# Sample-path retention attention regrouped by head pairs: masked query table, state matmuls, PSUM layout and evacuation, plus placement of the sample row norm

A Trainium2 kernel in raw Bass, reviewed for correctness before it was run.

## The reference

~~~python
import jax, jax.numpy as jnp
from jax import lax
import numpy as np
D_MODEL = 1024
BATCH = 1
SEQ = 512
DEPTH = 2
DEC_BATCH = 8
DEC_SEQ = 4
PAST_LEN = 4096
PAGE_SIZE = 128
MIX_WIDTH = D_MODEL
HEAD_DIM = 64
A_HEADS = 4
A_WIDTH = A_HEADS * HEAD_DIM
A_CHUNK = 128
B_GROUPS = 4
B_WIDTH = MIX_WIDTH // 4
CONV_W = 3
C_HEADS = 8
C_WIDTH = C_HEADS * HEAD_DIM
RET_CHUNK = 128
ROPE_BASE = 10000.0
D_FF = -(-8 * D_MODEL // (3 * 256)) * 256
IN_COLS = 2 * A_WIDTH + 3 * B_WIDTH + 4 * C_WIDTH
EPS = 1e-6
kernel_name = 'hybrid_gmlp_shortconv_retention_step'
def rmsnorm(x, g):
    xf = x.astype(jnp.float32)
    y = xf * lax.rsqrt(jnp.mean(xf * xf, -1, keepdims=True) + EPS)
    return (y * g.astype(jnp.float32)).astype(x.dtype)
def layernorm(x, g, b):
    xf = x.astype(jnp.float32)
    mu = jnp.mean(xf, -1, keepdims=True)
    xc = xf - mu
    y = xc * lax.rsqrt(jnp.mean(xc * xc, -1, keepdims=True) + EPS)
    return (y * g.astype(jnp.float32) + b.astype(jnp.float32)).astype(x.dtype)
def split_cols(p):
    sizes = [A_WIDTH] * 2 + [B_WIDTH] * 3 + [C_WIDTH] * 4
    offs, acc = [], 0
    for s in sizes[:-1]:
        acc += s
        offs.append(acc)
    return jnp.split(p, offs, axis=-1)
def chunk_mlp(u, v, w_s, b_s, ln_g, ln_b):
    bt, L, _ = u.shape
    n = min(A_CHUNK, L)
    vn = layernorm(v, ln_g, ln_b)
    vh = vn.reshape(bt, L // n, n, A_HEADS, HEAD_DIM)
    w = w_s[:, :n, :n] * jnp.tril(jnp.ones((n, n), w_s.dtype))
    mixed = jnp.einsum('hij,bcjhd->bcihd', w, vh) + jnp.transpose(b_s[:, :n])[None, None, :, :, None]
    return u * mixed.reshape(bt, L, A_WIDTH), vn.reshape(bt, L, A_HEADS, HEAD_DIM)
def short_conv(bg, cg, xb, conv_w, buf):
    L = xb.shape[1]
    z = cg * xb
    zp = jnp.concatenate([buf.astype(z.dtype), z], axis=1)
    y = zp[:, 0:L] * conv_w[0]
    for tap in range(1, CONV_W):
        y = y + zp[:, tap:tap + L] * conv_w[tap]
    return bg * y, zp[:, -(CONV_W - 1):]
def rope(x, pos):
    half = x.shape[-1] // 2
    inv = ROPE_BASE ** (-jnp.arange(half, dtype=jnp.float32) / half)
    ang = pos[:, None] * inv[None, :]
    cos = jnp.cos(ang)[None, :, None, :]
    sin = jnp.sin(ang)[None, :, None, :]
    x1, x2 = x[..., :half], x[..., half:]
    return jnp.concatenate([x1 * cos - x2 * sin, x2 * cos + x1 * sin], axis=-1)
def retention_scan(q, k, v, s0):
    bt, L, H, d = q.shape
    c = min(RET_CHUNK, L)
    n = L // c
    log_g = jnp.log(1.0 - 2.0 ** (-5.0 - jnp.arange(H, dtype=jnp.float32)))
    i = jnp.arange(c, dtype=jnp.float32)
    diff = i[:, None] - i[None, :]
    dmask = jnp.where(diff >= 0, jnp.exp(log_g[:, None, None] * jnp.maximum(diff, 0.0)), 0.0)
    q_dec = jnp.exp(log_g[None, :] * (i[:, None] + 1.0))
    k_dec = jnp.exp(log_g[None, :] * (c - 1.0 - i)[:, None])
    chunk_dec = jnp.exp(log_g * c)
    def to_chunks(t):
        return t.reshape(bt, n, c, H, d).transpose(1, 0, 2, 3, 4)
    def step(S, qkv):
        qc, kc, vc = qkv
        sc = jnp.einsum('bihd,bjhd->bhij', qc, kc) * dmask[None]
        o = jnp.einsum('bhij,bjhe->bihe', sc, vc) + jnp.einsum('bihd,bhde->bihe', qc * q_dec[None, :, :, None], S)
        S = chunk_dec[None, :, None, None] * S + jnp.einsum('bjhd,bjhe->bhde', kc * k_dec[None, :, :, None], vc)
        return S, o
    S, o = lax.scan(step, s0, (to_chunks(q), to_chunks(k), to_chunks(v)))
    return o.transpose(1, 0, 2, 3, 4).reshape(bt, L, H, d), S
def retention(q, k, v, g, s0, pos0):
    bt, L, _ = q.shape
    f32 = jnp.float32
    pos = jnp.arange(L, dtype=f32) + pos0
    qh = rope(q.astype(f32).reshape(bt, L, C_HEADS, HEAD_DIM), pos) * (HEAD_DIM ** -0.5)
    kh = rope(k.astype(f32).reshape(bt, L, C_HEADS, HEAD_DIM), pos)
    vh = v.astype(f32).reshape(bt, L, C_HEADS, HEAD_DIM)
    o, S = retention_scan(qh, kh, vh, s0.astype(f32))
    o = o * lax.rsqrt(jnp.mean(o * o, -1, keepdims=True) + EPS)
    out = o.reshape(bt, L, C_WIDTH) * jax.nn.silu(g.astype(f32))
    return out.astype(q.dtype), S
def layer(x, conv_buf, ret_s, pos0, w_in, w_out, w_s, b_s, ln_g, ln_b, conv_w,
          g_pre_mix, g_post_mix, g_pre_ffn, g_post_ffn, w_gate, w_up, w_down):
    h = rmsnorm(x, g_pre_mix)
    p = jnp.einsum('bld,dc->blc', h, w_in)
    a_u, a_v, b_b, b_c, b_x, c_q, c_k, c_v, c_g = split_cols(p)
    a_out, a_vrows = chunk_mlp(a_u, a_v, w_s, b_s, ln_g, ln_b)
    b_out, new_buf = short_conv(b_b, b_c, b_x, conv_w, conv_buf)
    c_out, new_s = retention(c_q, c_k, c_v, c_g, ret_s, pos0)
    m = jnp.einsum('blc,cd->bld', jnp.concatenate([a_out, b_out, c_out], axis=-1), w_out)
    x = x + rmsnorm(m, g_post_mix)
    h = rmsnorm(x, g_pre_ffn)
    f = jax.nn.silu(h @ w_gate) * (h @ w_up)
    x = x + rmsnorm(f @ w_down, g_post_ffn)
    return x, a_vrows, new_buf, new_s.astype(x.dtype)
def setup_inputs(seed: int = 0) -> dict:
    key = jax.random.key(seed)
    ks = jax.random.split(key, 24)
    nrm = jax.random.normal
    f32 = jnp.float32
    return {
        'x_prompt': nrm(ks[0], (BATCH, SEQ, D_MODEL), f32),
        'x_sample': nrm(ks[1], (DEC_BATCH, DEC_SEQ, D_MODEL), f32),
        'state_ret': nrm(ks[2], (DEPTH, DEC_BATCH, C_HEADS, HEAD_DIM, HEAD_DIM), f32),
        'state_conv': nrm(ks[3], (DEPTH, DEC_BATCH, CONV_W - 1, B_WIDTH), f32),
        'w_in': nrm(ks[4], (DEPTH, D_MODEL, IN_COLS), f32) * D_MODEL ** -0.5,
        'w_out': nrm(ks[5], (DEPTH, MIX_WIDTH, D_MODEL), f32) * MIX_WIDTH ** -0.5,
        'w_s': nrm(ks[6], (DEPTH, A_HEADS, A_CHUNK, A_CHUNK), f32) * A_CHUNK ** -0.5,
        'b_s': 1.0 + 0.1 * nrm(ks[7], (DEPTH, A_HEADS, A_CHUNK), f32),
        'ln_g': 1.0 + 0.05 * nrm(ks[8], (DEPTH, A_WIDTH), f32),
        'ln_b': 0.02 * nrm(ks[9], (DEPTH, A_WIDTH), f32),
        'conv_w': nrm(ks[10], (DEPTH, CONV_W, B_WIDTH), f32) * CONV_W ** -0.5,
        'g_pre_mix': 1.0 + 0.05 * nrm(ks[11], (DEPTH, D_MODEL), f32),
        'g_post_mix': 1.0 + 0.05 * nrm(ks[12], (DEPTH, D_MODEL), f32),
        'g_pre_ffn': 1.0 + 0.05 * nrm(ks[13], (DEPTH, D_MODEL), f32),
        'g_post_ffn': 1.0 + 0.05 * nrm(ks[14], (DEPTH, D_MODEL), f32),
        'w_gate': nrm(ks[15], (DEPTH, D_MODEL, D_FF), f32) * D_MODEL ** -0.5,
        'w_up': nrm(ks[16], (DEPTH, D_MODEL, D_FF), f32) * D_MODEL ** -0.5,
        'w_down': nrm(ks[17], (DEPTH, D_FF, D_MODEL), f32) * D_FF ** -0.5,
    }
def reference(x_prompt, x_sample, state_ret, state_conv, w_in, w_out, w_s, b_s, ln_g, ln_b, conv_w,
              g_pre_mix, g_post_mix, g_pre_ffn, g_post_ffn, w_gate, w_up, w_down):
    yp, ys = x_prompt, x_sample
    rp, rs, cp, cs, vs = [], [], [], [], []
    for l in range(DEPTH):
        params = (w_in[l], w_out[l], w_s[l], b_s[l], ln_g[l], ln_b[l], conv_w[l],
                  g_pre_mix[l], g_post_mix[l], g_pre_ffn[l], g_post_ffn[l],
                  w_gate[l], w_up[l], w_down[l])
        buf0 = jnp.zeros((yp.shape[0], CONV_W - 1, B_WIDTH), yp.dtype)
        s0 = jnp.zeros((yp.shape[0], C_HEADS, HEAD_DIM, HEAD_DIM), jnp.float32)
        yp, _, buf_p, s_p = layer(yp, buf0, s0, 0, *params)
        ys, v_s, buf_s, s_s = layer(ys, state_conv[l], state_ret[l], PAST_LEN, *params)
        rp.append(s_p)
        rs.append(s_s)
        cp.append(buf_p)
        cs.append(buf_s)
        vs.append(v_s)
    return (yp, ys, jnp.stack(rp), jnp.stack(rs), jnp.stack(cp), jnp.stack(cs), jnp.stack(vs))
_drawn_inputs = setup_inputs
def setup_inputs(seed=0):
    import zlib
    import numpy as np
    out = dict(_drawn_inputs(seed))
    spreads = {}
    factors = {'ln_b': 2.877}
    for name, (base, spread) in spreads.items():
        noise = np.random.default_rng([zlib.crc32(name.encode()), seed]).standard_normal(out[name].shape)
        drawn = base * np.exp(spread * noise) if base else spread * noise
        out[name] = __import__('jax').numpy.asarray(drawn.astype(out[name].dtype))
    for name, factor in factors.items():
        out[name] = (out[name] * factor).astype(out[name].dtype)
    return out
~~~

## The kernel before

This version passed the check below.

Parts that the change does not touch are left out, as marked.

~~~python
from contextlib import ExitStack
import numpy as np
import concourse.bass as bass
from concourse import mybir
F32 = mybir.dt.float32
F32R = mybir.dt.float32r
ACT = mybir.ActivationFunctionType
ALU = mybir.AluOpType
P = 128
DEPTH, D, FF = 2, 1024, 2816
SEQ, DB, DS = 512, 8, 4
NS = DB * DS
T = SEQ + NS
H2 = T // 2
CH = 128
NC = SEQ // CH
HEADS, HD, AHEADS = 8, 64, 4
HP = HEADS // 2
AW = BW = 256
INC = 3328
KT = D // P
FT = FF // P
EPS = 1e-6
K01, K23, V01, V23, Q01, Q23, AV, AU, BB, BC, BX, G01, G23 = range(13)
WIN_COLUMNS = [7, 8, 9, 10, 5, 6, 1, 0, 2, 3, 4, 11, 12]
N_WIN = 2 * len(WIN_COLUMNS)
N_WOUT = 8
N_FFN = 4 * (FF // 256)
DOWN = [(pair, sum(ks[:i]), nk)
        for pair, ks in enumerate(3 * [[4, 4, 4, 4, 4, 2]] + [[2, 2, 2, 2, 4, 4, 4, 2]])
        for i, nk in enumerate(ks)]
DOWN_TAIL = 3
N_DOWN = len(DOWN)
OUT0, FFN0, DOWN0 = N_WIN, N_WIN + N_WOUT, N_WIN + N_WOUT + N_FFN
UNITS = DOWN0 + N_DOWN
RING = 4
USES = [sum(1 for u in range(UNITS) if u % RING == s) for s in range(RING)]
LEAD = 2
TASKS_AFTER = {
    4: ["setup_weights"], 5: ["setup_rows"], 6: ["turn_k0", "turn_k1"], 7: ["turn_k2", "turn_k3"],
    8: ["turn_v0", "turn_v1"], 9: ["turn_v2"], 10: ["turn_v3"], 13: ["scores0"], 14: ["turn_av"],
    15: ["turn_av_s"], 16: ["chunk0"], 17: ["mix_tokens", "norm_o0"], 18: ["chunk1"],
    19: ["mix_tokens_s", "norm_o1"], 20: ["chunk2"], 21: ["norm_o2"], 22: ["chunk3"],
    23: ["attend_s", "norm_o3"], 24: ["norm_o4", "state_s0"], 25: ["state_s1"],
}
TASK = {name: n + 1 for n, name in enumerate(t for ts in TASKS_AFTER.values() for t in ts)}
OUT_ORDER = [(0, 0), (1, 0), (0, 1), (1, 1), (2, 0), (2, 1), (3, 0), (3, 1)]
BY_SCALAR, BY_VECTOR = [0, 1, 2, 3, 4, 6, 8], [5, 7, 9]
OUT_LAST = {2: 0, 3: 1, 5: 2, 7: 3}
G_PRE_MIX, G_POST_MIX, G_PRE_FFN, G_POST_FFN, CONV = 0, 8, 16, 24, 32
NPRM = 38
C_ID, C_BLK, C_CDEC, C_CDECS, C_KDEC, C_KDECS, C_BMASK, C_REP, C_SEL = 0, 128, 256, 260, 264, 272, 280, 288, 320
N_CONST = 576
T_DM, T_DMS, T_COS, T_SIN, T_QD, T_TRIL, T_TRILS = 0, 1024, 1280, 1824, 2368, 3008, 3136
N_TAB = 3168
def tables():
    f = np.float32
    log_g = np.log(1.0 - 2.0 ** (-5.0 - np.arange(HEADS)))
    scale = HD ** -0.5
    c = np.zeros((P, N_CONST), f)
    c[:, C_ID:C_ID + P] = np.eye(P)
    c[:, C_BLK:C_BLK + P] = np.kron(np.eye(2), np.full((HD, HD), 1.0 / HD))
    part_head = np.arange(P) // HD
    for hp in range(HP):
        c[:, C_CDEC + hp] = np.exp(log_g[2 * hp + part_head] * CH)
        c[:, C_CDECS + hp] = np.exp(log_g[2 * hp + part_head] * DS)
    j = np.arange(P)
    js = np.arange(NS)
    c[:, C_KDEC:C_KDEC + HEADS] = np.exp(log_g[None] * (CH - 1 - j)[:, None])
    c[:NS, C_KDECS:C_KDECS + HEADS] = np.exp(log_g[None] * (DS - 1 - js % DS)[:, None])
    c[:NS, C_BMASK:C_BMASK + DB] = js[:, None] // DS == np.arange(DB)[None]
    c[:DS, C_REP:C_REP + NS] = np.arange(DS)[:, None] == js[None] % DS
    for hp in range(2):
        for h in range(AHEADS):
            c[h, C_SEL + P * hp:C_SEL + P * (hp + 1)] = part_head + 2 * hp == h
    t = np.zeros((P, N_TAB), f)
    diff = j[None] - j[:, None]
    dm = np.where(diff[None] >= 0, np.exp(log_g[:, None, None] * np.maximum(diff, 0)[None]), 0) * scale
    order = sorted(range(HEADS), key=by_parity)
    t[:, T_DM:T_DM + 1024] = dm[order].transpose(1, 0, 2).reshape(P, -1)
    ds_ = js[None] - js[:, None]
    same = (js[None] // DS == js[:, None] // DS) & (ds_ >= 0)
    dms = np.where(same[None], np.exp(log_g[:, None, None] * np.maximum(ds_, 0)[None]), 0) * scale
    t[:NS, T_DMS:T_DMS + 256] = dms[order].transpose(1, 0, 2).reshape(NS, -1)
    half = HD // 2
    inv = (10000.0 ** (-np.arange(half) / half)).astype(f)
    pos = np.concatenate([np.arange(SEQ), np.tile(4096 + np.arange(DS), DB)]).astype(f)
    ang = (pos[None] * inv[j % half][:, None]).astype(f)
    sign = np.where((j // half) % 2 == 0, -1.0, 1.0)[:, None]
    t[:, T_COS:T_COS + T] = np.cos(ang)
    t[:, T_SIN:T_SIN + T] = np.sin(ang) * sign
    qi = np.concatenate([j, js % DS]) + 1.0
    for hp in range(HP):
        t[:, T_QD + 160 * hp:T_QD + 160 * (hp + 1)] = np.exp(log_g[2 * hp + part_head][:, None] * qi[None]) * scale
    t[:, T_TRIL:T_TRIL + P] = diff >= 0
    t[:NS, T_TRILS:T_TRILS + NS] = same
    return c, t
def by_parity(h):
    return 4 * (h % 2) + h // 2
class Signal:
    def __init__(self, sem, per_layer):
        self.sem, self.per, self.n = sem, per_layer, 0
    def at(self, layer, n):
        return layer * self.per + n
VEC_OWN = 37
class Own(Signal):
    def mark(self, ins):
        ins.then_inc(self.sem, 1)
        self.n += 1
        return self.n
def build(nc, x_prompt, x_sample, state_ret, state_conv, w_in, w_out, w_s, b_s, ln_g, ln_b, conv_w,
          g_pre_mix, g_post_mix, g_pre_ffn, g_post_ffn, w_gate, w_up, w_down, const, table,
          y_prompt, y_sample, ret_prompt, ret_sample, conv_prompt, conv_sample, chunkv_sample):
    ctx = ExitStack()
    with ctx:
        at = [(nc.sbuf_base + 31) // 32 * 32]
        def sb(name, shape, dt=F32, where=None):
            size = 4 * int(np.prod(shape[1:]))
            if where is None:
                where = at[0]
# ... lines 121 to 136 left out
        E = [sb(f"evac{i}", [P, 2, T]) for i in range(2)]
# ... lines 138 to 141 left out
        w_hi = [sb(f"w_hi{s}", [P, 4, 256], F32R) for s in range(RING)]
        w_lo = [sb(f"w_lo{s}", [P, 4, 256], F32R, place[f"w_raw{s}"]) for s in range(RING)]
        mix0 = at[0]
        f_hi = sb("f_hi", [P, FT, T], F32R)
        f_lo = sb("f_lo", [P, FT, T], F32R)
        ffn_end = at[0]
        at[0] = mix0
        tab = sb("tab", [P, N_TAB])
        v_tok = sb("v_tok", [P, NC + 1, 512])
        k_tok = sb("k_tok", [P, NC + 1, 512])
        qo = sb("qo", [P, HP, T])
        c_lo = sb("c_lo", [P, HP, T], F32R, place["qo"])
        kT = sb("kT", [P, HP, T])
        qd = sb("qd", [P, HP, CH], F32, place["r_post"])
        rn = sb("rn", [P, 2, HP, CH], F32, place["acc"])
        qds = sb("qds", [P, HP, NS])
        probs = sb("probs", [P, 2, HEADS, CH])
        ws_in = sb("ws_in", [P, AHEADS, CH], F32, place["probs"])
        vexp = sb("vexp", [NS, 4, DB, HD], F32, place["probs"])
        sg = sb("sg", [P, HP, T])
        c_hi = sb("c_hi", [P, HP, T], F32R, place["sg"])
        z_p = sb("z_p", [P, 2, SEQ + 2], F32, place["sg"])
        z_s = sb("z_s", [P, 2, DB, DS + 2], F32, place["sg"] + 4 * 2 * (SEQ + 2) + 16)
        a_u = sb("a_u", [P, 2, T])
        a_lo = sb("a_lo", [P, 2, T], F32R, place["a_u"])
        b_b = sb("b_b", [P, 2, T])
        b_lo = sb("b_lo", [P, 2, T], F32R, place["b_b"])
        ab_hi = sb("ab_hi", [P, 4, T], F32R)
        z_last = sb("z_last", [P, 2, 2 + 2 * DB])
        vn = sb("vn", [P, NC + 1, AW])
        ln_row = sb("ln_row", [1, 2, AW], F32, place["vn"])
        bs_row = sb("bs_row", [AHEADS, P], F32, place["vn"] + 2048)
        sc_in = sb("sc_in", [2 * DB, BW], F32, place["vn"] + 2560)
        st_p = sb("st_p", [P, HP, HD])
        st_s = sb("st_s", [P, HP, DB, HD])
        ws_t = sb("ws_t", [P, AHEADS, CH])
        z_rows = sb("z_rows", [2 + 2 * DB, BW], F32, place["ws_t"])
        ws_s = sb("ws_s", [NS, AHEADS, NS])
        bs = sb("bs", [P, 2, CH])
        ln = sb("ln", [P, 2, AW])
        probs_s = sb("probs_s", [NS, HEADS, NS], F32, place["ln"])
        bn = sb("bn", [P, NC + 1, 6])
        mv = sb("mv", [P, NC + 1, 2])
# ... lines 185 to 189 left out
        ps = ctx.enter_context(nc.psum_tensor("ps", [P, 8, 512], F32))
        def sem(name):
            return ctx.enter_context(nc.semaphore(name))
# ... lines 193 to 271 left out
        def pair_done(eng, layer, half, done, n, pos, more=0):
            if half == 0:
                eng.wait_ge(done.sem, done.at(layer, n))
            else:
                eng.wait_ge(w_used[pos % RING], USES[pos % RING] * layer + pos // RING + more + 2)
        def over(ap, shape):
            return ap.to_broadcast(shape)
        @block.sync
# ... lines 280 to 355 left out
        def _(pe):
# ... lines 357 to 393 left out
            def from_f(k):
                return f_hi[:, k, :], f_lo[:, k, :]
            def sum_squares(layer, squares, n, sums, bank, half):
                pe.wait_ge(squares.sem, squares.at(layer, n))
                for ct in range(2):
                    mm = pe.matmul(ps[:, bank, 0:H2], ones[:], acc[:, ct, cols(half)],
# ... lines 400 to 438 left out
            with pe.Fori(0, DEPTH) as l:
# ... lines 440 to 503 left out
                def attend(c):
# ... lines 505 to 513 left out
                    for h in range(HEADS):
                        rows = slice(HD * (h % 2), HD * (h % 2) + HD)
                        out = ps[rows, 6, P * (h // 2):P * (h // 2) + P]
                        pe.matmul(out, v_tok[:, c, HD * h:HD * h + HD], probs[:, c % 2, by_parity(h), :],
                                  start=True, stop=(c == 0))
                        if c:
                            pe.matmul(out, st_p[rows, h // 2, :], qd[rows, h // 2, :], start=False, stop=True)
                    for h in range(HEADS):
                        rows = slice(HD * (h % 2), HD * (h % 2) + HD)
                        mm = pe.matmul(ps[rows, 7, HD * (h // 2):HD * (h // 2) + HD],
                                       k_tok[:, c, HD * h:HD * h + HD], v_tok[:, c, HD * h:HD * h + HD],
                                       start=True, stop=True)
                    return mm
                def norm_o(c):
                    n = HP * CH if c < NC else HP * NS
                    after(o_squared, c + 1)
                    after(state_made, min(c + 1, NC))
                    if c == NC:
                        after(o_rooted, NC)
                    task_done(pe.matmul(ps[:, 7, 0:n], cst[:, C_BLK:C_BLK + P],
                                        rn[:, c % 2].rearrange("p q i -> p (q i)")[:, 0:n], start=True, stop=True))
                def scores_s():
                    for h in range(HEADS):
                        rows = slice(HD * (h % 2), HD * (h % 2) + HD)
                        mm = pe.matmul(ps[0:NS, 4 + h % 2, NS * (h // 2):NS * (h // 2) + NS], kT[rows, h // 2, SEQ:T],
                                       qo[rows, h // 2, SEQ:T], start=True, stop=True)
                    return mm
                def attend_s():
                    after(probs_made, 5)
                    after(o_made, 4)
                    for h in range(HEADS):
                        rows = slice(HD * (h % 2), HD * (h % 2) + HD)
                        base = NS * (h // 2)
                        pe.matmul(ps[rows, 6, base:base + NS], v_tok[0:NS, NC, HD * h:HD * h + HD],
                                  probs_s[:, by_parity(h), :], start=True, stop=False, skip_group_check=True)
                        for b in range(DB):
                            pe.matmul(ps[rows, 6, base + DS * b:base + DS * b + DS], st_s[rows, h // 2, b, :],
                                      qds[rows, h // 2, DS * b:DS * b + DS], start=False, stop=(b == DB - 1),
                                      skip_group_check=True)
                    after(z_last_made, 1)
                    after(probs_made, 5)
                    for ct in range(2):
                        tr = transpose(ps[0:2 + 2 * DB, 5, P * ct:P * ct + P], z_last[:, ct, :], ident)
                    task_done(tr)
                def state_s(r, banks):
                    after(values_spread, r + 1)
                    for i, hp in enumerate((2 * r, 2 * r + 1)):
                        for e in range(2):
                            h = 2 * hp + e
                            mm = pe.matmul(ps[HD * e:HD * e + HD, banks[i], 0:512],
                                           k_tok[0:NS, NC, HD * h:HD * h + HD],
                                           vexp[:, 2 * i + e].rearrange("p b e -> p (b e)"),
                                           start=True, stop=True)
                    task_done(mm)
                def mix_tokens():
                    after(probs_made, 2)
                    after(vn_made, 2)
                    for h in range(AHEADS):
                        for c in range(NC):
                            mm = pe.matmul(ps[HD * (h % 2):HD * (h % 2) + HD, 4 + h // 2, P * c:P * c + P],
                                           vn[:, c, HD * h:HD * h + HD], ws_t[:, h, :], start=True, stop=True)
                    task_done(mm)
                def mix_tokens_s():
                    after(probs_made, 3)
                    alone(pe)
                    for h in range(AHEADS):
                        mm = pe.matmul(ps[HD * (h % 2):HD * (h % 2) + HD, 4, NS * (h // 2):NS * (h // 2) + NS],
                                       vn[0:NS, NC, HD * h:HD * h + HD], ws_s[:, h, :], start=True, stop=True)
                    task_done(mm)
                def first_scores():
# ... lines 584 to 699 left out
        def _(act):
# ... lines 701 to 708 left out
            def split(layer, pos, more=0, nk=4):
                s = pos % RING
                act.wait_ge(w_landed[s], (USES[s] * layer + pos // RING + more + 1) * 16)
                act.activation(w_hi[s][:, 0:nk, :], w_raw[s][:, 0:nk, :], ACT.Copy).then_inc(w_hi_made[s], 1)
            for c in range(NC + 1):
                act.wait_ge(turned_in, c + 1)
# ... lines 715 to 719 left out
            with act.Fori(0, DEPTH) as l:
                def after(signal, n):
                    act.wait_ge(signal.sem, signal.at(l, n))
                def pre_half(norm, gain, half, updated, splits):
                    for pair in range(4):
                        updated(pair)
                        for ct in range(2):
                            k = 2 * pair + ct
                            act.activation(h_hi[:, k, cols(half)], x[:, k, cols(half)], ACT.Copy,
                                           scale=prm[:, gain + k:gain + k + 1]).then_inc(h_hi_made.sem, 1)
                        for pos in splits.get(pair, []) if half == 0 else []:
                            split(l, pos)
                        if half and pair >= 2:
                            act.wait_ge(pre_acc.sem, pre_acc.at(l, 6 * norm + pair - 1))
                        act.activation(square_room(half, pair), x[:, 2 * pair:2 * pair + 2, cols(half)],
                                       ACT.Square).then_inc(pre_sq.sem, 1)
                def root_table():
                    act.activation(spare[:], eps[:], ACT.Sqrt)
                def pre_root_half(norm, half):
                    act.wait_ge(pre_sum.sem, pre_sum.at(l, 2 * norm + half + 1))
                    act.activation(r_pre[:, 0, cols(half)], ps[:, 6 - 6 * half, 0:H2], ACT.Sqrt,
                                   bias=eps[:, 0:1], scale=1.0 / D).then_inc(pre_root.sem, 1)
                def post_half(norm, pair, gain, pos, half):
                    group = pair % 2
# ... lines 744 to 751 left out
                    for ct in range(2):
                        k = 2 * pair + ct
                        act.activation(y[:, k, cols(half)], ps[:, 4 * group + 2 * half + ct, 0:H2], ACT.Copy,
                                       scale=prm[:, gain + k:gain + k + 1]).then_inc(y_made.sem, 1)
                def post_root_half(norm, half):
                    act.wait_ge(post_sum.sem, post_sum.at(l, 2 * norm + half + 1))
                    act.activation(r_post[:, 0, cols(half)], ps[:, 2 + half, 0:H2], ACT.Sqrt,
                                   bias=eps[:, 0:1], scale=1.0 / D).then_inc(post_root.sem, 1)
                split(l, 0)
                act.wait_ge(prm_ready.sem, prm_ready.at(l, 1))
# ... lines 762 to 765 left out
                def swap(pair, n):
                    act.wait_ge(win_out.sem, win_out.at(l, 2 * pair + 2))
                    if n:
                        act.wait_ge(roped.sem, roped.at(l, n))
                    for qd_ in range(4):
                        to = 32 * (qd_ ^ 1)
                        ins = act.activation(acc[to:to + 32], E[pair % 2][32 * qd_:32 * qd_ + 32], ACT.Copy)
                    ins.then_inc(swapped.sem, 1)
                def v_tok_out(hp):
                    after(mix_pe, TASK[f"turn_v{hp}"])
                    act.activation(v_tok[:, 0:NC, P * hp:P * hp + P],
                                   ps[:, 4 + hp % 2, :].rearrange("p (c f) -> p c f", c=NC), ACT.Copy)\
                       .then_inc(v_tok_made.sem, 1)
                    if hp == HP - 1:
                        act.activation(v_tok[0:NS, NC, :], ps[0:NS, 7, :], ACT.Copy).then_inc(v_tok_made.sem, 1)
                def o_out(c):
                    after(mix_pe, TASK[f"chunk{c}" if c < NC else "attend_s"])
                    m = CH if c < NC else NS
                    o = ps[:, 6, 0:HP * m].rearrange("p (q i) -> p q i", q=HP)
                    if c >= 2:
                        after(o_normed, c - 1)
                    squares = rn[:, c % 2].rearrange("p q i -> p (q i)")[:, 0:HP * m]
                    act.activation(squares, ps[:, 6, 0:HP * m], ACT.Square).then_inc(o_squared.sem, 1)
                    if c:
                        after(q_decayed, c)
                    act.activation(qo[:, :, CH * c:CH * c + m], o, ACT.Copy).then_inc(o_made.sem, 1)
                def o_root(c):
                    after(mix_pe, TASK[f"norm_o{c}"])
                    n = HP * (CH if c < NC else NS)
                    act.activation(rn[:, c % 2].rearrange("p q i -> p (q i)")[:, 0:n], ps[:, 7, 0:n], ACT.Sqrt,
                                   bias=eps[:, 0:1]).then_inc(o_rooted.sem, 1)
                def ln_root(m, chunks, n):
                    after(ln_stats, n)
                    act.activation(rstd[0:m, chunks], mv[0:m, chunks, 1], ACT.Sqrt, bias=eps[0:m, 0:1])\
                       .then_inc(ln_rooted.sem, 1)
                for u in range(2, N_WIN):
# ... lines 802 to 822 left out
                    if u == 20:
                        after(a_made, 2)
                        act.activation(ab_hi[:, 0:2, :], a_u[:], ACT.Copy).then_inc(ab_hi_made.sem, 1)
                    if u == 21:
                        after(z_made, 1)
# ... lines 828 to 832 left out
                    if u == 23:
                        o_out(NC)
                        after(b_made, 1)
                        act.activation(ab_hi[:, 2:4, :], b_b[:], ACT.Copy).then_inc(ab_hi_made.sem, 1)
                    if u == 24:
                        o_root(NC)
# ... lines 839 to 843 left out
                for i in range(2):
                    after(c_made, i + 1)
                    act.activation(c_hi[:, 2 * i:2 * i + 2, :], qo[:, 2 * i:2 * i + 2, :], ACT.Copy).then_inc(c_hi_made.sem, 1)
                for n in range(N_WOUT):
                    split(l, OUT0 + n + LEAD)
# ... lines 849 to 897 left out
        def _(vec):
# ... lines 899 to 917 left out
            with vec.Fori(0, DEPTH) as l:
# ... lines 919 to 923 left out
                def low_tiles(norm, gain, half, pair):
                    for k in (2 * pair, 2 * pair + 1):
                        vec.wait_ge(h_hi_made.sem, h_hi_made.at(l, 16 * norm + 8 * half + k + 1))
                        vec.scalar_tensor_tensor(h_lo[:, k, cols(half)], x[:, k, cols(half)],
                                                 prm[:, gain + k:gain + k + 1], h_hi[:, k, cols(half)],
                                                 ALU.mult, ALU.subtract).then_inc(h_lo_made.sem, 1)
                def add_squares(norm, half):
                    for pair in range(1, 4):
# ... lines 932 to 941 left out
                def scaled_out(dst, group, half, out, done, n, pos, more=0):
                    pair_done(vec, l, half, done, n, pos, more)
                    vec.tensor_tensor(dst[:, :, cols(half)], bank_pair(group, half),
                                      over(r_pre[:, :, cols(half)], [P, 2, H2]), ALU.mult).then_inc(out.sem, 1)
                def post_add(norm, pair, half):
                    n = 6 * norm + 2 * (pair - 1) + half
# ... lines 948 to 975 left out
                def rope(pair, n, dst):
                    hp = 2 * (n % 2)
                    cos = over(tab[:, T_COS:T_COS + T].rearrange("p (o t) -> p o t", o=1), [P, 2, T])
                    sin = over(tab[:, T_SIN:T_SIN + T].rearrange("p (o t) -> p o t", o=1), [P, 2, T])
                    out = dst[:, hp:hp + 2, :]
                    vec.tensor_tensor(out, E[pair % 2][:], cos, ALU.mult)
                    vec.wait_ge(swapped.sem, swapped.at(l, n + 1))
                    then(vec.tensor_tensor(acc[:], acc[:], sin, ALU.mult))
                    vec.tensor_tensor(out, out, acc[:], ALU.add).then_inc(roped.sem, 1)
                def k_tok_out(hp):
                    after(mix_pe, TASK[f"turn_k{hp}"])
                    kdec = cst[:, C_KDEC + 2 * hp:C_KDEC + 2 * hp + 2]
                    for e in range(2):
                        ins = vec.tensor_scalar(
                            k_tok[:, 0:NC, P * hp + HD * e:P * hp + HD * e + HD],
                            ps[:, 4 + hp % 2, :].rearrange("p (c f) -> p c f", c=NC)[:, :, HD * e:HD * e + HD],
                            kdec[:, e:e + 1], None, ALU.mult)
                    ins.then_inc(k_tok_made.sem, 1)
                    if hp == HP - 1:
                        vec.tensor_tensor(
                            k_tok[0:NS, NC, :].rearrange("p (h d) -> p h d", h=HEADS),
                            ps[0:NS, 6, :].rearrange("p (h d) -> p h d", h=HEADS),
                            over(cst[0:NS, C_KDECS:C_KDECS + HEADS].rearrange("p (h o) -> p h o", o=1),
                                 [NS, HEADS, HD]), ALU.mult).then_inc(k_tok_made.sem, 1)
                def probs_out(c):
                    after(mix_pe, TASK[f"chunk{c - 1}" if c else "scores0"])
                    vec.tensor_tensor(probs[:, c % 2].rearrange("p h i -> p (h i)"),
                                           ps[:, 4:6, :].rearrange("p b i -> p (b i)"),
                                           tab[:, T_DM:T_DM + 1024], ALU.mult).then_inc(probs_made.sem, 1)
                def q_decay(c):
                    qdec = tab[:, T_QD:T_QD + 640].rearrange("p (q i) -> p q i", q=HP)
                    vec.tensor_tensor(qd[:], qo[:, :, P * c:P * c + P], qdec[:, :, 0:CH], ALU.mult).then_inc(q_decayed.sem, 1)
                def state_out(c):
                    upd = ps[:, 7, 0:HP * HD].rearrange("p (q e) -> p q e", q=HP)
                    if c == 0:
                        vec.tensor_copy(st_p[:], upd).then_inc(state_made.sem, 1)
                        return
                    dec = over(cst[:, C_CDEC:C_CDEC + HP].rearrange("p (q o) -> p q o", o=1), [P, HP, HD])
                    then(vec.tensor_tensor(st_p[:], st_p[:], dec, ALU.mult))
                    vec.tensor_tensor(st_p[:], st_p[:], upd, ALU.add).then_inc(state_made.sem, 1)
                def o_norm(c):
                    m = CH if c < NC else NS
                    r = rn[:, c % 2].rearrange("p q i -> p (q i)")[:, 0:HP * m]
                    oo = qo[:, :, CH * c:CH * c + m]
                    after(o_rooted, c + 1)
                    then(vec.reciprocal(r, r))
                    vec.tensor_tensor(oo, oo, r.rearrange("p (q i) -> p q i", q=HP), ALU.mult)\
                       .then_inc(o_normed.sem, 1)
                def norm_stats(chunks, src, m, n):
                    for c in chunks:
# ... lines 1026 to 1032 left out
                def norm_rows(chunks, src, m, n):
                    part = slice(chunks[0], chunks[-1] + 1)
                    after(ln_rooted, n)
                    then(vec.reciprocal(rstd[0:m, part], rstd[0:m, part]))
# ... lines 1037 to 1047 left out
                for u in range(2, N_WIN):
# ... lines 1049 to 1076 left out
                    if u == 4:
# ... lines 1078 to 1080 left out
                        vec.tensor_tensor(ws_t[:], ps[:, 4, :].rearrange("p (h i) -> p h i", h=AHEADS),
                                          over(tab[:, T_TRIL:T_TRIL + P].rearrange("p (o i) -> p o i", o=1),
                                               [P, AHEADS, CH]), ALU.mult).then_inc(spatial_made.sem, 1)
                        vec.tensor_copy(ln[:].rearrange("p a c -> p (a c)"), ps[:, 5, :])
                    if u == 5:
                        after(mix_pe, TASK["setup_rows"])
                        vec.tensor_copy(bs[:].rearrange("p a c -> p (a c)"), ps[:, 7, 0:256])
                        for ct in range(2):
                            vec.tensor_copy(z_s[:, ct, :, 0:2],
                                            ps[:, 7, 256 + 2 * DB * ct:256 + 2 * DB * (ct + 1)]
                                            .rearrange("p (b w) -> p b w", w=2))
                        vec.tensor_tensor(ws_s[:], ps[0:NS, 6, 0:NS * AHEADS].rearrange("p (h i) -> p h i", h=AHEADS),
                                          over(tab[0:NS, T_TRILS:T_TRILS + NS].rearrange("p (o i) -> p o i", o=1),
                                               [NS, AHEADS, NS]), ALU.mult).then_inc(setup_read.sem, 1)
                        after(setup_read, 1)
                        rope(K23, 1, kT)
                    if kh and pair in (Q01, Q23):
                        rope(pair, pair - Q01 + 2, qo)
                    for hp in range(HP):
                        if f"turn_k{hp}" in TASKS_AFTER.get(u, []):
                            k_tok_out(hp)
                    if u == 13:
                        probs_out(0)
                    if u == 14:
                        after(mix_pe, TASK["turn_av"])
                        norm_stats(*prompt_rows)
                    if u == 15:
                        norm_rows(*prompt_rows)
                        after(mix_pe, TASK["turn_av_s"])
                        norm_stats(*sample_rows)
                    if u == 16:
                        norm_rows(*sample_rows)
                    if u in (16, 18, 20):
                        c = (u - 16) // 2
                        probs_out(c + 1)
                        q_decay(c + 1)
                        state_out(c)
                    if u in (17, 19, 21, 23):
                        o_norm((u - 17) // 2)
                    if u == 17:
                        after(mix_pe, TASK["mix_tokens"])
                        mixed = ps[:, 4:6, :].rearrange("p h (c i) -> p h c i", c=NC)
                        for hp in range(2):
                            ins = vec.tensor_tensor(E[1][:, hp, 0:SEQ].rearrange("p (c i) -> p c i", c=NC),
                                                    mixed[:, hp], over(bs[:, hp:hp + 1, :], [P, NC, CH]), ALU.add)
                        ins.then_inc(mixed_read.sem, 1)
                        after(mixed_read, 1)
                        vec.tensor_tensor(a_u[:, :, 0:SEQ], a_u[:, :, 0:SEQ], E[1][:, :, 0:SEQ], ALU.mult).then_inc(a_made.sem, 1)
                    if u == 19:
                        after(mix_pe, TASK["mix_tokens_s"])
                        for hp in range(2):
                            ins = vec.tensor_tensor(E[0][:, hp, 0:NS].rearrange("p (b t) -> p b t", t=DS),
                                                    ps[:, 4, NS * hp:NS * hp + NS].rearrange("p (b t) -> p b t", t=DS),
                                                    over(bs[:, hp:hp + 1, 0:DS], [P, DB, DS]), ALU.add)
                        ins.then_inc(mixed_read.sem, 1)
                        after(mixed_read, 2)
                        vec.tensor_tensor(a_u[:, :, SEQ:T], a_u[:, :, SEQ:T], E[0][:, :, 0:NS], ALU.mult).then_inc(a_made.sem, 1)
                    if u == 21:
                        zi = [E[BC % 2], E[BX % 2]]
                        vec.tensor_tensor(z_p[:, :, 2:], zi[0][:, :, 0:SEQ], zi[1][:, :, 0:SEQ], ALU.mult)
                        for ct in range(2):
                            ins = vec.tensor_tensor(z_s[:, ct, :, 2:],
                                                    zi[0][:, ct, SEQ:T].rearrange("p (b t) -> p b t", t=DS),
                                                    zi[1][:, ct, SEQ:T].rearrange("p (b t) -> p b t", t=DS), ALU.mult)
                        ins.then_inc(z_made.sem, 1)
                        after(z_made, 1)
                        out = E[BC % 2]
                        for tap in range(3):
                            for ct in range(2):
                                w = prm[:, CONV + 2 * tap + ct:CONV + 2 * tap + ct + 1]
                                pairs = ((out[:, ct, 0:SEQ], z_p[:, ct, tap:tap + SEQ]),
                                         (out[:, ct, SEQ:T].rearrange("p (b t) -> p b t", t=DS),
                                          z_s[:, ct, :, tap:tap + DS]))
                                for o, z in pairs:
                                    if tap == 0:
                                        ins = vec.tensor_scalar(o, z, w, None, ALU.mult)
                                    else:
                                        ins = vec.scalar_tensor_tensor(o, z, w, o, ALU.mult, ALU.add)
                            then(ins)
                        vec.tensor_tensor(b_b[:], b_b[:], out[:], ALU.mult).then_inc(b_made.sem, 1)
                        after(ab_hi_made, 1)
                        vec.tensor_tensor(a_lo[:], a_u[:], ab_hi[:, 0:2, :], ALU.subtract).then_inc(ab_lo_made.sem, 1)
                        qdec = tab[:, T_QD:T_QD + 640].rearrange("p (q i) -> p q i", q=HP)
                        vec.tensor_tensor(qds[:], qo[:, :, SEQ:T], qdec[:, :, CH:CH + NS], ALU.mult).then_inc(q_decayed.sem, 1)
                    if u == 22:
                        after(mix_pe, TASK["chunk3"])
                        state_out(3)
                        vec.tensor_tensor(probs_s[:].rearrange("p (e q) i -> p e (q i)", e=2), ps[0:NS, 4:6, 0:HP * NS],
                                          tab[0:NS, T_DMS:T_DMS + 256].rearrange("p (e r) -> p e r", e=2), ALU.mult).then_inc(probs_made.sem, 1)
                    def expand(r):
                        for i in range(4):
                            h = 4 * r + i
                            v = v_tok[0:NS, NC, HD * h:HD * h + HD].rearrange("p (o e) -> p o e", o=1)
                            m = cst[0:NS, C_BMASK:C_BMASK + DB].rearrange("p (b o) -> p b o", o=1)
                            ins = vec.tensor_tensor(vexp[:, i], over(v, [NS, DB, HD]), over(m, [NS, DB, HD]), ALU.mult)
                        ins.then_inc(values_spread.sem, 1)
                    def state_s_out(r, banks):
                        for i, hp in enumerate((2 * r, 2 * r + 1)):
                            ins = vec.scalar_tensor_tensor(
                                st_s[:, hp].rearrange("p b e -> p (b e)"), st_s[:, hp].rearrange("p b e -> p (b e)"),
                                cst[:, C_CDECS + hp:C_CDECS + hp + 1], ps[:, banks[i], 0:512], ALU.mult, ALU.add)
                            ins.then_inc(sample_state.sem, 1)
                    if u == 23:
                        after(mix_pe, TASK["attend_s"])
                        vec.tensor_copy(z_rows[:], ps[0:2 + 2 * DB, 5, 0:BW]).then_inc(z_rows_made.sem, 1)
                        expand(0)
                        after(ab_hi_made, 2)
# ... lines 1188 to 1196 left out
                for i in range(2):
                    after(silu_g, i + 1)
                    oo = qo[:, 2 * i:2 * i + 2, :]
                    vec.tensor_tensor(oo, oo, sg[:, 2 * i:2 * i + 2, :], ALU.mult).then_inc(c_made.sem, 1)
                for i in range(2):
                    after(c_hi_made, i + 1)
# ... lines 1203 to 1224 left out
                def ffn_pair(j, first):
# ... lines 1226 to 1239 left out
                    for half in range(2):
# ... lines 1241 to 1243 left out
                        vec.tensor_tensor(acc[:, :, cols(half)], acc[:, :, cols(half)], E[1][:, :, cols(half)],
                                          ALU.mult).then_inc(f_made.sem, 1)
                    for half in range(2):
                        vec.wait_ge(f_hi_made.sem, f_hi_made.at(l, j * 2 + half + 1))
# ... lines 1248 to 1274 left out
_INS = ["x_prompt", "x_sample", "state_ret", "state_conv", "w_in", "w_out", "w_s", "b_s", "ln_g", "ln_b", "conv_w",
        "g_pre_mix", "g_post_mix", "g_pre_ffn", "g_post_ffn", "w_gate", "w_up", "w_down"]
_OUTS = [(1, SEQ, D), (DB, DS, D), (DEPTH, 1, HEADS, HD, HD), (DEPTH, DB, HEADS, HD, HD),
         (DEPTH, 1, 2, BW), (DEPTH, DB, 2, BW), (DEPTH, DB, DS, AHEADS, HD)]
def kernel(**inputs):
# ... lines 1280 to 1285 left out
    for name, a in named.items():
        arrays[f"in_{name}"] = a
        args.append(nc.dram_tensor(f"in_{name}", a.shape, mybir.dt.from_np(a.dtype), kind="ExternalInput").ap())
    for i, shape in enumerate(_OUTS):
        args.append(nc.dram_tensor(f"out_{i}", shape, F32, kind="ExternalOutput").ap())
# ... lines 1291 to 1294 left out
~~~

## The change

The sample branch of retention multiplies each sequence's carried state by the decayed queries. The change handles two heads in one matmul. `qds` gets a masked copy per head (zeros on the other head's 64 partitions), so a full 128-row contraction against `st_s[:, hp, b, :]` gives both heads side by side in the columns of partitions 0-63, and 64 tiny state matmuls become 32. The scalar engine then moves the two column groups back to the two partition halves of `rn` and `qo`. The decay table shrinks to four sample steps per head, and the sample layer-norm rows are written directly after their statistics.

~~~diff
--- before.py
+++ after.py
@@ -50,10 +50,10 @@
 G_PRE_MIX, G_POST_MIX, G_PRE_FFN, G_POST_FFN, CONV = 0, 8, 16, 24, 32
 NPRM = 38
 C_ID, C_BLK, C_CDEC, C_CDECS, C_KDEC, C_KDECS, C_BMASK, C_REP, C_SEL = 0, 128, 256, 260, 264, 272, 280, 288, 320
 N_CONST = 576
-T_DM, T_DMS, T_COS, T_SIN, T_QD, T_TRIL, T_TRILS = 0, 1024, 1280, 1824, 2368, 3008, 3136
-N_TAB = 3168
+T_DM, T_DMS, T_COS, T_SIN, T_QD, T_QDS, T_TRIL, T_TRILS = 0, 1024, 1280, 1824, 2368, 2880, 2912, 3040
+N_TAB = 3072
 def tables():
     f = np.float32
     log_g = np.log(1.0 - 2.0 ** (-5.0 - np.arange(HEADS)))
     scale = HD ** -0.5
@@ -88,11 +88,13 @@
     ang = (pos[None] * inv[j % half][:, None]).astype(f)
     sign = np.where((j // half) % 2 == 0, -1.0, 1.0)[:, None]
     t[:, T_COS:T_COS + T] = np.cos(ang)
     t[:, T_SIN:T_SIN + T] = np.sin(ang) * sign
-    qi = np.concatenate([j, js % DS]) + 1.0
     for hp in range(HP):
-        t[:, T_QD + 160 * hp:T_QD + 160 * (hp + 1)] = np.exp(log_g[2 * hp + part_head][:, None] * qi[None]) * scale
+        dec = np.exp(log_g[2 * hp + part_head][:, None] * (j + 1.0)[None]) * scale
+        t[:, T_QD + CH * hp:T_QD + CH * (hp + 1)] = dec
+        for e in range(2):
+            t[:, T_QDS + DS * (2 * hp + e):T_QDS + DS * (2 * hp + e + 1)] = dec[:, :DS] * (part_head == e)[:, None]
     t[:, T_TRIL:T_TRIL + P] = diff >= 0
     t[:NS, T_TRILS:T_TRILS + NS] = same
     return c, t
 def by_parity(h):
@@ -153,9 +155,9 @@
         c_lo = sb("c_lo", [P, HP, T], F32R, place["qo"])
         kT = sb("kT", [P, HP, T])
         qd = sb("qd", [P, HP, CH], F32, place["r_post"])
         rn = sb("rn", [P, 2, HP, CH], F32, place["acc"])
-        qds = sb("qds", [P, HP, NS])
+        qds = sb("qds", [P, HP, 2, DB, DS])
         probs = sb("probs", [P, 2, HEADS, CH])
         ws_in = sb("ws_in", [P, AHEADS, CH], F32, place["probs"])
         vexp = sb("vexp", [NS, 4, DB, HD], F32, place["probs"])
         sg = sb("sg", [P, HP, T])
@@ -540,17 +542,18 @@
                     return mm
                 def attend_s():
                     after(probs_made, 5)
                     after(o_made, 4)
-                    for h in range(HEADS):
-                        rows = slice(HD * (h % 2), HD * (h % 2) + HD)
-                        base = NS * (h // 2)
-                        pe.matmul(ps[rows, 6, base:base + NS], v_tok[0:NS, NC, HD * h:HD * h + HD],
-                                  probs_s[:, by_parity(h), :], start=True, stop=False, skip_group_check=True)
+                    for hp in range(HP):
+                        out = ps[0:HD, 6, 2 * NS * hp:2 * NS * hp + 2 * NS]
+                        for e in range(2):
+                            h = 2 * hp + e
+                            pe.matmul(out[:, NS * e:NS * e + NS], v_tok[0:NS, NC, HD * h:HD * h + HD],
+                                      probs_s[:, by_parity(h), :], start=True, stop=False, skip_group_check=True)
+                        across = out.rearrange("p (e b t) -> p e b t", e=2, b=DB)
                         for b in range(DB):
-                            pe.matmul(ps[rows, 6, base + DS * b:base + DS * b + DS], st_s[rows, h // 2, b, :],
-                                      qds[rows, h // 2, DS * b:DS * b + DS], start=False, stop=(b == DB - 1),
-                                      skip_group_check=True)
+                            pe.matmul(across[:, :, b, :], st_s[:, hp, b, :], qds[:, hp, :, b, :],
+                                      start=False, stop=(b == DB - 1), skip_group_check=True)
                     after(z_last_made, 1)
                     after(probs_made, 5)
                     for ct in range(2):
                         tr = transpose(ps[0:2 + 2 * DB, 5, P * ct:P * ct + P], z_last[:, ct, :], ident)
@@ -779,9 +782,21 @@
                     if hp == HP - 1:
                         act.activation(v_tok[0:NS, NC, :], ps[0:NS, 7, :], ACT.Copy).then_inc(v_tok_made.sem, 1)
                 def o_out(c):
                     after(mix_pe, TASK[f"chunk{c}" if c < NC else "attend_s"])
-                    m = CH if c < NC else NS
+                    if c == NC:
+                        o = ps[0:HD, 6, 0:HEADS * NS].rearrange("p (q e i) -> p q e i", q=HP, e=2)
+                        after(o_normed, c - 1)
+                        for e in range(2):
+                            squares = rn[HD * e:HD * e + HD, 0].rearrange("p q i -> p (q i)")[:, 0:HP * NS]
+                            ins = act.activation(squares.rearrange("p (q i) -> p q i", q=HP), o[:, :, e], ACT.Square)
+                        ins.then_inc(o_squared.sem, 1)
+                        after(q_decayed, c)
+                        for e in range(2):
+                            ins = act.activation(qo[HD * e:HD * e + HD, :, SEQ:T], o[:, :, e], ACT.Copy)
+                        ins.then_inc(o_made.sem, 1)
+                        return
+                    m = CH
                     o = ps[:, 6, 0:HP * m].rearrange("p (q i) -> p q i", q=HP)
                     if c >= 2:
                         after(o_normed, c - 1)
                     squares = rn[:, c % 2].rearrange("p q i -> p (q i)")[:, 0:HP * m]
@@ -1002,10 +1017,10 @@
                     vec.tensor_tensor(probs[:, c % 2].rearrange("p h i -> p (h i)"),
                                            ps[:, 4:6, :].rearrange("p b i -> p (b i)"),
                                            tab[:, T_DM:T_DM + 1024], ALU.mult).then_inc(probs_made.sem, 1)
                 def q_decay(c):
-                    qdec = tab[:, T_QD:T_QD + 640].rearrange("p (q i) -> p q i", q=HP)
-                    vec.tensor_tensor(qd[:], qo[:, :, P * c:P * c + P], qdec[:, :, 0:CH], ALU.mult).then_inc(q_decayed.sem, 1)
+                    qdec = tab[:, T_QD:T_QD + HP * CH].rearrange("p (q i) -> p q i", q=HP)
+                    vec.tensor_tensor(qd[:], qo[:, :, P * c:P * c + P], qdec, ALU.mult).then_inc(q_decayed.sem, 1)
                 def state_out(c):
                     upd = ps[:, 7, 0:HP * HD].rearrange("p (q e) -> p q e", q=HP)
                     if c == 0:
                         vec.tensor_copy(st_p[:], upd).then_inc(state_made.sem, 1)
@@ -1107,9 +1122,8 @@
                     if u == 15:
                         norm_rows(*prompt_rows)
                         after(mix_pe, TASK["turn_av_s"])
                         norm_stats(*sample_rows)
-                    if u == 16:
                         norm_rows(*sample_rows)
                     if u in (16, 18, 20):
                         c = (u - 16) // 2
                         probs_out(c + 1)
@@ -1159,10 +1173,15 @@
                             then(ins)
                         vec.tensor_tensor(b_b[:], b_b[:], out[:], ALU.mult).then_inc(b_made.sem, 1)
                         after(ab_hi_made, 1)
                         vec.tensor_tensor(a_lo[:], a_u[:], ab_hi[:, 0:2, :], ALU.subtract).then_inc(ab_lo_made.sem, 1)
-                        qdec = tab[:, T_QD:T_QD + 640].rearrange("p (q i) -> p q i", q=HP)
-                        vec.tensor_tensor(qds[:], qo[:, :, SEQ:T], qdec[:, :, CH:CH + NS], ALU.mult).then_inc(q_decayed.sem, 1)
+                        for hp in range(HP):
+                            qdec = tab[:, T_QDS + 2 * DS * hp:T_QDS + 2 * DS * (hp + 1)]
+                            q = qo[:, hp, SEQ:T].rearrange("p (o b t) -> p o b t", o=1, t=DS)
+                            ins = vec.tensor_tensor(qds[:, hp], over(q, [P, 2, DB, DS]),
+                                                    over(qdec.rearrange("p (e o t) -> p e o t", e=2, o=1), [P, 2, DB, DS]),
+                                                    ALU.mult)
+                        ins.then_inc(q_decayed.sem, 1)
                     if u == 22:
                         after(mix_pe, TASK["chunk3"])
                         state_out(3)
                         vec.tensor_tensor(probs_s[:].rearrange("p (e q) i -> p e (q i)", e=2), ps[0:NS, 4:6, 0:HP * NS],
~~~

## The check

The check is the build for the chip, then a run in the instruction-level simulator with its race detector on. The run must end, and the outputs must be finite and agree with the reference within bounds. The ways it can end:

A. it passes
B. a data race: two accesses to the same memory (SBUF, PSUM or DRAM) that nothing orders, a PSUM bank conflict among them
C. a semaphore race: a wait that different increments can meet, or an increment or clear that is not ordered with a wait and can change what the wait sees
D. deadlock or hang: instructions wait on each other for ever, whether the build finds the cycle, the simulator stops, or the run times out
E. NaN or inf turns up in an output or on the way
F. wrong values: finite, but they differ from the reference by more than the check allows
G. a read of memory that was never written or still holds another tile's data, or an access out of bounds
H. the build refuses the kernel: no space, an operand or instruction that the hardware rules do not allow, or a check of the builder such as low-precision accumulation
I. the chip stops the program with an error

## The review, before the run

**PSUM bank 6 in `attend_s` (least trusted).** The old code opened a head with `start=True` and finished its eight `start=False` state matmuls before the next `start=True` on the same partitions. Heads of opposite parity sat in different quadrants.

The new code puts both heads of a pair on partitions 0-63: `out = ps[0:HD, 6, 2 * NS * hp:2 * NS * hp + 2 * NS]`. It issues both openers, each `start=True, stop=False`, before any state matmul. The Trainium skill's page "PSUM — Partial Sum Buffer" says a start matmul clears the written-bits of the whole 2 KiB bank on the quadrants it writes, leaving the data alone. A later non-start matmul overwrites wherever the bit is clear.

Trace for hp=0:
- e=0 start clears bank 6 on quadrants 0-1, writes columns 0..31 and sets their bits.
- e=1 start clears the same bank and quadrants again, including columns 0..31. It writes 32..63 and sets only those bits.
- The b=0 state matmul writes `across[:, :, 0, :]`, columns 0..3 and 32..35. Columns 32..35 accumulate. Columns 0..3 have clear bits, so the `v_tok`/`probs_s` product there is replaced.
- b=1..7 do the same to the rest of 0..31.

The same happens for every hp, so heads 0, 2, 4 and 6 keep only the state term and lose the intra-chunk term. The lost term is up to four products of about (q·k/8)·v, comparable to the state term, so RMS normalisation cannot hide it. `y_sample` goes wrong in layer 0, and layer 1's sample outputs inherit it. All values stay finite. `skip_group_check=True` on every matmul here silences the group check. A single start per bank would have been enough, since e=1's columns would then have had clear bits.

**Bank 6 ordering.** `after(o_made, 4)` puts the chunk 3 evacuation before the openers. `o_out(NC)` waits on `TASK["attend_s"]`. Safe.

**`qds`.** It is written by four vector instructions with one increment on the last. PE waits on `probs_made` 5, which vector raises later, at u=22. `q_decayed` still totals 4 per layer (three `q_decay`, one `qds`), matching `after(q_decayed, c)` with c=4.

**Mask and table.** `dec[:, :DS] * (part_head == e)` zeroes the other head's rows. Offsets: 2368+4·128=2880, +32=2912, +128=3040, +32=3072=`N_TAB`. `q_decay` reads exactly 512 columns. Correct.

**`o_out(NC)`.** The view `(q e i)` matches columns 64·hp+32·e+i. Writes go to partitions 64e..64e+63, so `rn[:, 0]` columns 0..127 and `qo[:, :, SEQ:T]` are fully written. `after(o_normed, 3)` frees `rn[:, 0]` from chunk 2. `o_squared` and `o_made` still rise once each. `swap` already copies across partitions on ACT.

**Operand shapes.** The `qds` product has three free dimensions, with zero steps on both inputs, and is issued per hp, so it should fit a 3-D pattern. The matmul output is [64, 2, 4] inside one bank.

**Space.** `qds` grows by 512 bytes per partition and `tab` shrinks by 384, a net 128 bytes. The mixing region already exceeds the FFN region that shares its base. Earlier allocations are partly hidden, leaving a small risk.

**`norm_rows(*sample_rows)` at u=15.** It waits for the ACT root that follows `ln_stats` 2, which vector has just produced. Only the start of u=16 on vector now comes later. Nothing visible on ACT needs that part before the root. The number of `then` marks does not change, so `VEC_OWN` is unaffected.

**Numerics.** The masked zeros add exact zeros because `st_s` is finite.

Chances: A 5, B 1, C 1, D 2, E 1, F 86, G 1, H 3, I 0.

Forecast: F

## The result

The version gave wrong values.

~~~text
output 0 (1, 512, 1024): relative error 3.619e-06 (under 2e-2 is asked for); farthest at (0, 6, 177): -0.9336287379264832 for -0.9336826801300049
output 1 (8, 4, 1024): relative error 3.760e-01 (under 2e-2 is asked for); farthest at (2, 3, 679): 1.1544333696365356 for -3.0624561309814453
output 2 (2, 1, 8, 64, 64): relative error 3.888e-06 (under 2e-2 is asked for); farthest at (0, 0, 7, 38, 9): -72.84429931640625 for -72.84476470947266
output 3 (2, 8, 8, 64, 64): relative error 2.424e-01 (under 2e-2 is asked for); farthest at (1, 3, 5, 51, 21): 6.271765232086182 for 1.0857419967651367
output 4 (2, 1, 2, 256): relative error 5.658e-06 (under 2e-2 is asked for); farthest at (0, 0, 0, 87): 4.185644149780273 for 4.185687065124512
output 5 (2, 8, 2, 256): relative error 2.945e-01 (under 2e-2 is asked for); farthest at (1, 2, 1, 150): 0.49578893184661865 for -1.8532087802886963
output 6 (2, 8, 4, 4, 64): relative error 1.930e-01 (under 2e-2 is asked for); farthest at (1, 3, 3, 3, 46): -1.2135746479034424 for 0.2243543565273285
~~~

## The repair

A later version passed the same check. Against the failing version:

~~~diff
--- before.py
+++ after.py
@@ -542,19 +542,20 @@
                     return mm
                 def attend_s():
                     after(probs_made, 5)
                     after(o_made, 4)
                     for hp in range(HP):
                         out = ps[0:HD, 6, 2 * NS * hp:2 * NS * hp + 2 * NS]
                         for e in range(2):
                             h = 2 * hp + e
                             pe.matmul(out[:, NS * e:NS * e + NS], v_tok[0:NS, NC, HD * h:HD * h + HD],
-                                      probs_s[:, by_parity(h), :], start=True, stop=False, skip_group_check=True)
+                                      probs_s[:, by_parity(h), :], start=(h == 0), stop=False,
+                                      skip_group_check=True)
                         across = out.rearrange("p (e b t) -> p e b t", e=2, b=DB)
                         for b in range(DB):
                             pe.matmul(across[:, :, b, :], st_s[:, hp, b, :], qds[:, hp, :, b, :],
                                       start=False, stop=(b == DB - 1), skip_group_check=True)
                     after(z_last_made, 1)
                     after(probs_made, 5)
                     for ct in range(2):
                         tr = transpose(ps[0:2 + 2 * DB, 5, P * ct:P * ct + P], z_last[:, ct, :], ident)
                     task_done(tr)
~~~

## Why

The fault is in `attend_s`, in the openers of each head pair: `probs_s[:, by_parity(h), :], start=True, stop=False, skip_group_check=True)`. Both heads of a pair now write partitions 0-63 of bank 6, through `out = ps[0:HD, 6, 2 * NS * hp:2 * NS * hp + 2 * NS]`. Both openers are issued before any state matmul of the pair.

The Trainium skill's page on PSUM states that a start matmul clears the written-bits, not the data, over the whole 2 KiB bank on the quadrants it writes. A matmul without start adds where the bit is set and overwrites where it is clear.

For hp=0 the order is as follows:

1. The e=0 opener clears the bits of bank 6 on partitions 0-63. It writes head 0's `v_tok`·`probs_s` product to columns 0-31 and sets their bits.
2. The e=1 opener clears the same bits again, those of columns 0-31 included. It writes columns 32-63 and sets only those.
3. For each b, `pe.matmul(across[:, :, b, :], st_s[:, hp, b, :], qds[:, hp, :, b, :],` writes four columns of each head. Head 1's columns add. Head 0's bits are clear, so its product is overwritten by the state term.

Every hp repeats this, so heads 0, 2, 4 and 6 lose the product of the current four tokens on the sample path. The start of a later pair does no further harm, because the earlier pair's sums are complete and clearing bits keeps the data.

In the version before, head h finished its eight state matmuls before the next start on its half of the partitions. Heads of the other parity lay in other quadrants, so the same flags were sound there.

The printed errors fit. Outputs 0, 2 and 4 belong to the prompt path and agree to about 4e-06 to 6e-06. Outputs 1, 3, 5 and 6 belong to the sample path and miss by 0.19 to 0.38. In outputs 3, 5 and 6 the farthest element has layer index 1. In layer 0 these three come from the projections of the untouched input and, for output 3, the given state, so the wrong retention output can reach them only through layer 1's input.

The repair changes one argument, to `start=(h == 0)`. Head 0's opener clears the bank's written-bits once on both quadrants. Every later opener finds its own columns' bits clear, overwrites the stale chunk 3 data there and sets the bits. The state matmuls of all heads then find set bits and add.

This cures the arithmetic and does not just quiet a check. `skip_group_check=True` was present in the version before, the failing one and the passing one. The masked table, the `qds` layout, the new `o_out(NC)` and the moved `norm_rows(*sample_rows)` are unchanged in the version that passed, so they played no part in the failure.

The evidence does not give the error per head or the state of `y_sample` after layer 0 alone.

## On a chip

A trn2 chip would also give wrong sample outputs, with no error raised: the Trainium skill's PSUM page reports as measured that a second start in the same bank and quadrant makes the first group's next non-start matmul overwrite its partial sum. No chip run of this kernel is shown.

## The review in hindsight

The review forecast F and named the cause. The deciding step was to follow the written-bits of bank 6 column by column for hp=0, rather than treat each head's disjoint columns as independent. That gave "Columns 0..3 have clear bits, so the `v_tok`/`probs_s` product there is replaced", and the comparison with the old order showed why the same flags had been sound before.

It also noted that `skip_group_check=True` stands on every matmul here, so that the group check was not applied to them, and its remark that "A single start per bank would have been enough" is the repair that passed. It cleared the mask, the offsets, the `o_out(NC)` view and the moved norm, all of which stayed unchanged in the passing version.

The claim that the lost term is "comparable to the state term" was an estimate that the review did not work out in full. The measured errors of 0.19 to 0.38 show only that the loss was large enough.

## What to carry to other kernels

When accumulation groups are moved onto the same PSUM bank and partitions, list the matmuls in issue order and track the written-bits, since a start clears them for the whole bank on those quadrants and not just for its own columns. Where two groups with disjoint columns are open together, check that only the first matmul issued there has start, that its output covers every quadrant the others write, and that no matmul in between has set bits in a later opener's columns. Where the group check is skipped, do not count on it to report the mistake; here the comparison with the reference showed it.
